# A change to a kernel

A Trainium2 kernel in Tile. Each change is traced through the code before it is run; then its result is given, and at the end why.

## The inputs

From the reference program:

~~~python
D_MODEL = 1024
BATCH = 1
SEQ = 256
DEPTH = 2
HEAD_DIM = 64
N_MIXERS = 2
MOBA_HEADS = 16
MOBA_BLOCK = 256
MOBA_TOPK = 3
MOBA_Q_CHUNK = 32
DIL_GROUPS = ((128, 1), (512, 4), (2048, 16))
DIL_HEADS_PER_GROUP = 4
DIL_HEADS = DIL_HEADS_PER_GROUP * len(DIL_GROUPS)
DIL_BLOCK = 128
D_FF = 4 * D_MODEL
ROPE_THETA = 10000.0
LN_EPS = 1e-5
DEEPNORM_ALPHA = (2.0 * DEPTH) ** 0.25
DEEPNORM_BETA = (8.0 * DEPTH) ** -0.25
N_LAYERS_A = (DEPTH + N_MIXERS - 1) // N_MIXERS
N_LAYERS_B = DEPTH // N_MIXERS
kernel_name = "hybrid_moba_dilated_sqrelu_deepnorm"
_drawn_inputs = setup_inputs
def setup_inputs(seed: int = 0) -> dict:
    key = jax.random.key(seed)
    ks = jax.random.split(key, 12)
    f32 = jnp.float32
    moba_w = MOBA_HEADS * HEAD_DIM
    dil_w = DIL_HEADS * HEAD_DIM
    x = jax.random.normal(ks[0], (BATCH, SEQ, D_MODEL), f32)
    moba_w_qkv = jax.random.normal(ks[1], (N_LAYERS_A, D_MODEL, 3 * moba_w), f32) * D_MODEL ** -0.5
    moba_w_o = jax.random.normal(ks[2], (N_LAYERS_A, moba_w, D_MODEL), f32) * (moba_w ** -0.5 * DEEPNORM_BETA)
    dil_w_qkv = jax.random.normal(ks[3], (N_LAYERS_B, D_MODEL, 3 * dil_w), f32) * D_MODEL ** -0.5
    dil_w_o = jax.random.normal(ks[4], (N_LAYERS_B, dil_w, D_MODEL), f32) * (dil_w ** -0.5 * DEEPNORM_BETA)
    mlp_w_in = jax.random.normal(ks[5], (DEPTH, D_MODEL, D_FF), f32) * D_MODEL ** -0.5
    mlp_w_out = jax.random.normal(ks[6], (DEPTH, D_FF, D_MODEL), f32) * (D_FF ** -0.5 * DEEPNORM_BETA)
    ln_mix_g = 1.0 + 0.02 * jax.random.normal(ks[7], (DEPTH, D_MODEL), f32)
    ln_mix_b = 0.02 * jax.random.normal(ks[8], (DEPTH, D_MODEL), f32)
    ln_mlp_g = 1.0 + 0.02 * jax.random.normal(ks[9], (DEPTH, D_MODEL), f32)
    ln_mlp_b = 0.02 * jax.random.normal(ks[10], (DEPTH, D_MODEL), f32)
    return {"x": x, "moba_w_qkv": moba_w_qkv, "moba_w_o": moba_w_o,
            "dil_w_qkv": dil_w_qkv, "dil_w_o": dil_w_o,
            "mlp_w_in": mlp_w_in, "mlp_w_out": mlp_w_out,
            "ln_mix_g": ln_mix_g, "ln_mix_b": ln_mix_b,
            "ln_mlp_g": ln_mlp_g, "ln_mlp_b": ln_mlp_b}
def setup_inputs(seed=0):
    import zlib
    import numpy as np
    out = dict(_drawn_inputs(seed))
    spreads = {}
    factors = {}
    for name, (base, spread) in spreads.items():
        noise = np.random.default_rng([zlib.crc32(name.encode()), seed]).standard_normal(out[name].shape)
        drawn = base * np.exp(spread * noise) if base else spread * noise
        out[name] = __import__('jax').numpy.asarray(drawn.astype(out[name].dtype))
    for name, factor in factors.items():
        out[name] = (out[name] * factor).astype(out[name].dtype)
    return out
~~~

## The kernel

This version passes the check below. Parts that the changes do not touch are left out, as marked.

~~~python
from contextlib import ExitStack
import concourse.bass as bass
import concourse.tile as tile
from concourse import mybir
from concourse._compat import with_exitstack
F32 = mybir.dt.float32
F32R = mybir.dt.float32r
BF16 = mybir.dt.bfloat16
AF = mybir.ActivationFunctionType
ALU = mybir.AluOpType
P = 128
S = 256
# ... lines 13 to 19 left out
DEPTH = 2
ALPHA = (2.0 * DEPTH) ** 0.25
# ... lines 22 to 24 left out
HUGE = 3.0e38
# ... lines 26 to 28 left out
ADD_ENG = "DVE"
ORDER0 = "qk-0 qk-1 x-0 v-0 s-0 x-1 qk-2 o-0 s-1 g-0 qk-3 o-1 s-2 b-0 s-3 v-1 t-2 p-3"
HEAD1 = '00'
STEPS = (
    "f1 p2 n42 p3 n53 p4 n64 p5 n75 p6 n86 p7 n97 p8 na8 p9 nb9 pa nca pb ndb pc nec pd nfd pe De z O0 O1 Of",
    "f1 p2 n42 p3 n53 p4 n64 p5 n75 p6 n86 p7 n97 p8 na8 p9 nb9 pa nca pb ndb pc nec pd nfd pe De z O0 O1 Of",
# ... lines 35 to 54 left out
STAGE_PARTS = (
    ((1, 3, NFIRST), ("DVE", "ACT", "ACT"), ((0, 1, "SP"), (2, 3, "ACT"))),
    ((2, NFIRST), ("DVE", "ACT"), ((0, 1, "SP"), (2, 2, "ACT"))),
# ... lines 58 to 62 left out
BEGIN = {"SP": 0.74, "DVE": 0.86, "ACT": 0.76, "POOL": 1.2, "PE": 0.78}
LAT = 0.14
LATS = {("DVE", "DVE"): 0.12, ("DVE", "POOL"): 0.2}
PE_OUT, PE_IN = 0.25, 0.4
PE_COLD = 5.3
ISSUE, FETCH = 0.47, 1.27
# ... lines 69 to 82 left out
class Buf:
# ... lines 84 to 95 left out
    def half(self, i, dtype):
        if (i, dtype) not in self.halves:
            self.halves[i, dtype] = self.pool.at([P, 512], dtype, self.tag, self.place, f"{self.name}_{i}_{dtype.name}", 2048 * i)
        return self.halves[i, dtype]
# ... lines 100 to 105 left out
    def bits(self):
        if "bits" not in self.halves:
            self.halves["bits"] = self.pool.at(self.shape, F32R, self.tag, self.place, self.name + "_bits")
        return self.halves["bits"]
# ... lines 110 to 116 left out
class Op:
    __slots__ = ("n", "eng", "cost", "fn", "preds", "succs", "bufs", "due", "wait", "ready", "end", "xfer", "early", "ahead")
class Plan:
    def __init__(self):
        self.ops = []
        self.caps = {}
        self.queue = {}
        self.first = {}
        self.reused = []
    def buf(self, pool, shape, dtype, tag, cap, name):
        b = Buf(pool, shape, dtype, tag, name)
        self.caps[tag] = cap
        q = self.queue.setdefault(tag, [])
# ... lines 130 to 134 left out
    def op(self, eng, cost, fn, reads=(), writes=(), xfer=0.0, early=0.0, ahead=0.0):
        o = Op()
        o.n, o.eng, o.cost, o.fn, o.xfer = len(self.ops), eng, cost, fn, xfer
        o.early, o.ahead = early, ahead
        o.preds, o.succs, o.bufs = set(), [], set()
        for group, is_write in ((reads, False), (writes, True)):
            for item in group:
                b, key = item if isinstance(item, tuple) else (item, None)
                o.bufs.add(b)
                for k, st in b.state.items():
                    if key is None or k is None or k == key:
                        if st[0] is not None:
                            o.preds.add(st[0])
                        if is_write:
                            o.preds.update(st[1])
                st = b.state.setdefault(key, [None, []])
                if is_write:
                    if key is None:
                        b.state = {None: [o, []]}
                    else:
                        st[0], st[1] = o, []
                else:
                    st[1].append(o)
        o.preds.discard(o)
        for p in o.preds:
            p.succs.append(o)
        for b in o.bufs:
            b.left += 1
            b.ops.append(o)
        self.ops.append(o)
        return o
    def order(self):
# ... lines 167 to 177 left out
        after = {}
# ... lines 179 to 182 left out
        for o in reversed(self.ops):
# ... lines 184 to 189 left out
            if o.due is None:
                o.due = t - o.early
# ... lines 192 to 205 left out
        def start_of(o):
# ... lines 207 to 213 left out
            for tag, bs in need.items():
                q = self.queue[tag]
# ... lines 216 to 226 left out
        while len(done) < total:
            best = None
            for e in engines:
# ... lines 230 to 234 left out
                s, o = min((x for x in lst if x[0] <= first), key=lambda x: (x[1].due + (x[1].cost if x[1].eng != "PE" and x[0] < BURST else 0.0), x[1].n))
# ... lines 236 to 251 left out
            for b in o.bufs:
                if not b.held:
                    b.place = min(slots[b.tag])[1]
                    slots[b.tag].remove(min(slots[b.tag]))
                    self.queue[b.tag].remove(b)
# ... lines 257 to 275 left out
        done.sort(key=lambda x: x[:2])
# ... lines 277 to 284 left out
PLACES = {
    "bst": (0, 96), "mx": (192, 32), "sm": (320, 32), "mv": (448, 32), "rstd": (544, 32), "w": (640, 4096),
# ... lines 287 to 329 left out
LAST_SPANS = (
    ("POOL", 0, 128, (0,), "ACT"), ("DVE", 128, 384, (0,), "SP"), ("DVE", 512, 384, (1, 2), "SP"),
    ("DVE", 896, 128, (2,), "ACT"),
)
PATIENT = {'DVE': 0.1, 'ACT': 0.1}
# ... lines 335 to 358 left out
):
# ... lines 360 to 366 left out
    ps_pool = ctx.enter_context(tc.tile_pool(name="ps", bufs=1, space=bass.MemoryType.PSUM))
# ... lines 368 to 382 left out
    def act(n, aps=0, sbuf=False):
        return n / 1200 + (0.093 if sbuf else 0.055) + 0.093 * aps
    def dve(n, aps=0, fast=False):
        return n / (1920 if fast else 960) + 0.07 + 0.06 * aps
    def dma(dst, src, reads=(), writes=(), nbytes=0, eng="SP"):
        queue = nc.sync if eng == "SP" else nc.scalar
        op(eng, ISSUE, lambda: queue.dma_start(dst(), src), reads, writes, xfer=nbytes)
    def split(n, src, hi, lo, r, whi, wlo, sbuf=False, hi_eng="ACT"):
        if hi_eng == "ACT":
            op("ACT", act(n, sbuf=sbuf), lambda: nc.scalar.activation(hi(), src(), AF.Copy), r, whi)
        else:
            op("DVE", dve(n), lambda: nc.vector.tensor_copy(hi(), src()), r, whi)
        op(
            "DVE", dve(n),
            lambda: nc.vector.tensor_tensor(lo(), src(), f32(hi()), op=ALU.subtract), list(r) + list(whi), wlo,
# ... lines 398 to 408 left out
    class Half:
# ... lines 410 to 416 left out
        def bits(self):
            return self.b.bits[:, self.i * 512 : self.i * 512 + 512]
    def load_w(src, n=1024):
        w = W()
        w.hi, w.lo = w_tile(), w_tile()
        dma(lambda: w.lo.raw[:, :n], src[:, :n], (), [(w.lo, 0)], P * n * 4)
        split(
            n, lambda: w.lo.raw[:, :n], lambda: w.hi.t[:, :n], lambda: w.lo.t[:, :n],
            [(w.lo, 0)], [(w.hi, 0)], [(w.lo, 0)], sbuf=True,
# ... lines 426 to 428 left out
    class Stage:
        def __init__(self, kt):
            self.kt, self.raw, self.hi, self.lo = kt, home(), w_tile(), w_tile()
# ... lines 432 to 437 left out
            for first, last, eng in loads:
                if (kt, first) in BEHIND:
                    n = BEHIND[kt, first]
                    c = slice(self.parts[first][0], self.parts[first][0] + n)
                    op("DVE", dve(n), lambda c=c: nc.vector.memset(self.raw.t[:, c], 0.0), (), [(self.raw, first)])
# ... lines 443 to 449 left out
            for i, (c0, c1) in list(enumerate(self.parts))[1:]:
                src = slice(c0, c1)
                split(
                    c1 - c0, lambda src=src: self.raw.t[:, src], lambda src=src: self.hi.t[:, src],
                    lambda src=src: self.lo.t[:, src], [(self.raw, i)], [(self.hi, i)], [(self.lo, i)], sbuf=True,
                    hi_eng=self.engines[i - 1],
                )
        def load(self, c0, c1, keys, eng):
            c = slice(c0, c1)
# ... lines 459 to 462 left out
        def part(self, j):
            return next(i for i, (c0, c1) in enumerate(self.parts) if c0 <= S + j * P < c1)
        def mms(self, ps, j, term):
            kt, hi, lo = self.kt, self.hi, self.lo
            c = slice(S + j * P, S + j * P + P)
            w, parts = ((hi, (0,)), (hi, (1,)), (lo, (0,)), (hi, (0, 1)))[term]
            side = slice(0, 512) if len(parts) == 2 else slice(S, 512) if (term if FIRST_WIDE else j % 2) else slice(0, S)
# ... lines 470 to 489 left out
    op("DVE", 0.07, lambda: nc.vector.memset(expo.t, -0.5), (), [expo])
    op("DVE", 0.07, lambda: nc.vector.memset(warm.t[:, 0:1], 1.0), (), [(warm, 0)])
# ... lines 492 to 514 left out
    def load_row(i, src):
        t = home()
        def go():
            for c in (slice(0, 512), slice(512, D)):
                nc.sync.dma_start(t.t[:, c], src[i].partition_broadcast(P)[:, c])
        if src is lnb:
            op("SP", ISSUE, go, (), [t], xfer=P * D * 4 * 1.6)
# ... lines 522 to 528 left out
    def mm_wstat_wide(tiles):
        def go_hi(ps, w, kt):
            both = xs[kt // 4].t[:, kt % 4, :, :].rearrange("p h s -> p (h s)")
            mm(ps.t, w.hi.t[:, kt * P : (kt + 1) * P], both, kt == 0, False)
        def go_lo(ps, w, kt):
            mm(ps.t[:, S:], w.lo.t[:, kt * P : (kt + 1) * P], xs[kt // 4].t[:, kt % 4, 0, :], False, kt == KT - 1)
        for ps, w in tiles:
            for kt in range(KT):
                op("PE", 0.2275, lambda a=(ps, w, kt): go_hi(*a), [(w.hi, 0)] + xk(kt, (0, 1)), [ps])
        for ps, w in tiles:
            for kt in range(KT):
                op("PE", 0.12, lambda a=(ps, w, kt): go_lo(*a), [(w.lo, 0)] + xk(kt, (0, 1)), [ps])
    def mm_xstat(ps, ws, m, n, late, ahead=0.0):
        t = slice(m * P, (m + 1) * P)
        per = 1024 // n
        def go(kt, terms, first, last):
            w = ws[kt // per]
            c = slice((kt % per) * n, (kt % per + 1) * n)
            for i, (x_part, w_part) in enumerate(terms):
                mm(
                    ps.t[:, :n], xs[kt // 4].t[:, kt % 4, x_part, t], (w.hi, w.lo)[w_part].t[:, c],
# ... lines 550 to 552 left out
        for terms, first, last in ((((0, 0), third[::-1]), True, False), ((third,), False, True)):
            for kt in range(KT):
                w = ws[kt // per]
                op(
                    "PE", len(terms) * (n / 2400 + 0.0135),
                    lambda kt=kt, terms=terms, first=first, last=last: go(kt, terms, first, last),
                    [((w.hi, w.lo)[i], 0) for i in {t[1] for t in terms}]
# ... lines 560 to 564 left out
    class Cells:
        def __init__(self):
            self.small = list(CELLS)
            self.big = list(BIG)
            self.half = []
        def take(self, dtype, wide=False):
            if wide and not self.half and self.big:
                tag = self.big.pop(0)
                b = mk([P, 1024], F32R, *tag)
                self.half = [(b, 0, tag), (b, 512, None)]
            if wide and self.half:
                b, c0, tag = self.half.pop(0)
# ... lines 577 to 588 left out
    def blocks(hi, lo, n):
        (h, hc, hk), (l, lc, lk) = hi, lo
# ... lines 591 to 594 left out
    def split_to(src, hi, lo, n):
        (t, c0, keys), (h, hc, hk), (l, lc, lk) = src, hi, lo
        split(n, part(t, c0, n), part(h, hc, n), part(l, lc, n), [(t, k) for k in keys], [(h, hk)], [(l, lk)], sbuf=True)
    def spare():
        return mk([P, 512], F32R, "ta", NTA), 0, 0
    def duo_sums(u, cells):
        t, c0, _ = u
# ... lines 602 to 604 left out
        def minus():
            two = lambda ap: ap.rearrange("p (i c) -> p i c", i=2)
            nc.vector.tensor_tensor(
                two(s.t[:, :S]), two(t.t[:, c0 + P : c0 + 3 * P]),
                t.t[:, c0 + 3 * P : c0 + 4 * P].unsqueeze(1).to_broadcast([P, 2, P]), op=ALU.subtract,
            )
        op("DVE", dve(S), minus, [(t, 0), (t, 1)], [(s, 0)])
        tt(P, r2, a22, s3, ALU.add, [(t, 0), (s, 0)], [(s, 1)])
        tt(P, s4, a12, r2, ALU.subtract, [(t, 0), (s, 1)], [(s, 2)])
# ... lines 614 to 619 left out
    def duo_head(pair, single, dma_sums):
        x = w_tile()
        hi, lo, q = single
        xk = [(x, 0), (x, 1)]
        h, l, raw = lambda: hi.half(q, F32R), lambda: lo.half(q, F32R), lambda: lo.half(q, F32)
        dma(lambda: x.raw, pair[:, :1024], (), xk, P * 1024 * 4)
        if dma_sums:
            if X0_ACT:
                op("ACT", act(512, 0, True), lambda: nc.scalar.activation(raw(), x.raw[:, :512], AF.Copy), xk[:1], [(lo, q)])
            else:
                dma(raw, pair[:, :512], (), [(lo, q)], P * 512 * 4)
            op(
                "POOL", 1.2, lambda: nc.gpsimd.dma_start(x.raw, pair[:, 512:1536], accum_op=ALU.add), xk, xk,
                xfer=P * 1024 * 8,
            )
            split(512, raw, h, l, [(lo, q)], [(hi, q)], [(lo, q)], sbuf=True)
        else:
            split(512, lambda: x.raw[:, :512], h, l, xk[:1], [(hi, q)], [(lo, q)], sbuf=True)
        return x, (h, l, [(hi, q), (lo, q)])
    def duo_rest(pair, x, dma_sums, y_dma):
# ... lines 640 to 651 left out
        if not dma_sums:
            tt(512, x0, x0, x1, ALU.add, xk, xk[:1])
            tt(512, x1, x1, y0, ALU.add, xk[1:] + yk[:1], xk[1:])
        if y_dma:
            op("POOL", 1.2, lambda: nc.gpsimd.dma_start(y0(), x0(), accum_op=ALU.add), yk[:1] + xk[:1], yk[:1], xfer=P * 512 * 8)
        else:
            tt(512, y0, y0, x0, ALU.add, yk[:1] + xk[:1], yk[:1])
        tt(512, y1, y1, y0, ALU.add, yk, yk[1:])
# ... lines 660 to 662 left out
    def begins(bank):
        fresh, bank.begun = not bank.begun, True
        return fresh
    def mm_duo(bank, a, w, last):
        ah, al, ak = a
        wh, wl, wk = w
        fresh = begins(bank)
        def go():
            for i, (x, y) in enumerate(((ah, wh), (ah, wl), (al, wh))):
                mm(bank.t, x(), y(), fresh and i == 0, last and i == 2)
        op("PE", 3 * (512 / 2400 + 0.0135), go, ak + wk, [bank])
    def rows_of(ahi, alo, j):
        def get(m):
            t = slice(m * P, (m + 1) * P)
            return (lambda: ahi.t[:, j, t]), (lambda: alo.t[:, j, t]), [(ahi, (j, m)), (alo, (j, m))]
        return get
    def mm_rows(pieces, item, m, behind=()):
# ... lines 680 to 682 left out
        def go():
            a, b = ah(), al()
            for (acc, c0, n), begin in zip(pieces, fresh):
                mm(acc.t[:, :n], a, w.hi.t[:, c0 : c0 + n], begin, False)
                mm(acc.t[:, :n], a, w.lo.t[:, c0 : c0 + n], False, False)
            for acc, c0, n in pieces:
                mm(acc.t[:, :n], b, w.hi.t[:, c0 : c0 + n], False, last)
        op(
            "PE", 3 * sum(p[2] / 2400 + 0.0135 for p in pieces), go,
            [(w.hi, 0), (w.lo, 0), *ak, *behind], [p[0] for p in pieces],
        )
    def tt(n, out_ap, a, b, alu, r, w, eng="DVE", extra=0.0):
        if eng == "DVE":
            op("DVE", dve(n) + extra, lambda: nc.vector.tensor_tensor(out_ap(), a(), b(), op=alu), r, w)
        else:
            op("POOL", n / 480 + 0.17, lambda: nc.gpsimd.tensor_tensor(out_ap(), a(), b(), op=alu), r, w)
    def stt(n, aps, dst, a, s, b, o0, o1, r, w):
        op(
            "DVE", dve(n, aps),
            lambda: nc.vector.scalar_tensor_tensor(dst(), a(), s(), b(), op0=o0, op1=o1), r, w,
        )
    def rotate(xy, ropet):
# ... lines 705 to 709 left out
        for half, ps in enumerate(xy):
# ... lines 711 to 713 left out
            if isinstance(ps, list):
                for i, bank in enumerate(ps):
                    c = slice(i * S, i * S + S)
                    op("ACT", act(S), lambda c=c, b=b, bank=bank: nc.scalar.activation(b.t[:, c], bank.t[:, S:], AF.Copy),
                       [bank], [(b, i)])
                    tt(S, lambda c=c, b=b: b.t[:, c], lambda bank=bank: bank.t[:, :S], lambda c=c, b=b: b.t[:, c], ALU.add,
                       [bank, (b, i)], [(b, i)])
                src = b
            for dst, i in ((a, half), (b, 1 - half)) if src is b else ((b, 1 - half), (a, half)):
                tt(512, lambda dst=dst: pair(dst.t), lambda src=src: pair(src.t), lambda i=i: table(i), ALU.mult,
# ... lines 724 to 727 left out
        for i, (a, b, alu) in enumerate(((xc, ys, ALU.subtract), (yc, xs_, ALU.add))):
            tt(512, lambda a=a: a.t, lambda a=a: a.t, lambda b=b: b.t, alu, [a, b], [a])
            hi, lo = mk([P, 512], F32R, f"q{i}hi", 1), mk([P, 512], F32R, f"q{i}lo", 1)
            split(512, lambda a=a: a.t, lambda hi=hi: hi.t, lambda lo=lo: lo.t, [a], [hi], [lo], sbuf=True)
            out.append((hi, lo))
# ... lines 733 to 738 left out
    for st in stages:
        todo = sorted((st.kt + j > 0, term, j) for term in ((1, 2) if FIRST_WIDE and st.kt else range(3)) for j in range(NFIRST))
        for _, term, j in todo:
            st.mms(first_ps[j if FIRST_WIDE else j // 2], j, 3 if FIRST_WIDE and st.kt and term == 1 else term)
            if st.kt == term == j == 0:
                idle(384, [(st.hi, 1), (xs[0], (0, 0, 0))])
    turns = {"score": 0, "prob": 0}
    def score(qk, spans, more=None):
        banks = [psum("tp") for _ in range(4)]
        def go():
            off = 0
            for m, keys in spans:
                n = keys.stop - keys.start
                for t in range(3):
                    for i, part in enumerate(qk):
                        for h, ps in enumerate(banks):
                            r = slice(32 * h, 32 * h + 32)
# ... lines 756 to 783 left out
    def mask_min(n, dst, src, mask, init, accum, r, w):
        op(
            "DVE", n / 960 + 0.076,
            lambda: nc.vector.tensor_tensor_reduce(
                out=dst(), in0=src(), in1=mask(), scale=-SCALE, scalar=init(), op0=ALU.add, op1=ALU.min,
# ... lines 789 to 792 left out
    def exps(n, e, bias, total, r, w):
        op(
            "ACT", act(n, 2, True),
            lambda: nc.scalar.activation(e(), e(), AF.Exp, bias=bias(), scale=-1.0, accum_out=total()), r, w,
        )
    def recip(sm):
        op("DVE", 0.08, lambda: nc.vector.reciprocal(sm.t, sm.t), [sm], [sm])
    def scale_by(n, e, s, r, w, layer):
        if SCALE_ACT[layer]:
            op("ACT", act(n, 1, True), lambda: nc.scalar.activation(e(), e(), AF.Copy, scale=s()), r, w)
        else:
            op("DVE", dve(n, 1, True), lambda: nc.vector.tensor_scalar(e(), e(), s(), None, op0=ALU.mult), r, w)
    def transposes(ps, pairs, r, ahead=None):
# ... lines 806 to 810 left out
    halves = (slice(0, P), slice(P, S))
    def copy_out(n, ps, tag):
        t = mk([P, 512], F32, tag, NTA if tag == "ta" else 2)
        op("ACT", act(n), lambda: nc.scalar.activation(t.t[:, :n], ps.t[:, :n], AF.Copy), [ps], [t])
        return t
    def weigh(o, v, vc, pt, n, c0, start, stop):
        for h in range(2):
            c = slice(vc + 64 * h, vc + 64 * h + 64)
            mm(o.t[64 * h : 64 * h + 64, c0 : c0 + n], v.t[:, c], pt(h), start, stop)
    def attn_out(o, c0, ahi, alo, j, src, key=None):
        keys = [(j, 0), (j, 1)]
        c = slice(c0, c0 + S)
        view = (lambda ap: ap.rearrange("p (a b c) -> p a b c", a=4, b=4)) if src else (lambda ap: ap)
        split(
            S, (lambda: o.t[:, c].rearrange("p (c b a) -> p a b c", a=4, b=4)) if src else (lambda: o.t[:, c]),
            lambda: view(ahi.t[:, j, :]), lambda: view(alo.t[:, j, :]), [(o, key)],
            [(ahi, k) for k in keys], [(alo, k) for k in keys],
        )
    def pv_causal(pairs, v, cols, ahi, alo, js, tag, homes=("pt0", "pt1")):
        pt0 = []
        for p0, p1, r0, r1 in pairs:
            t0 = psum("tp")
            transposes(
                t0,
                [(h * S, p0[h]) for h in range(2)] + [(h * S + P, lambda h=h, p1=p1: p1[h]()[:, 0:P]) for h in range(2)],
# ... lines 836 to 839 left out
        transposes(
            t1, [((2 * i + h) * P, lambda h=h, p1=x[1]: p1[h]()[:, P:S]) for i, x in enumerate(pairs) for h in range(2)],
# ... lines 842 to 845 left out
        def go():
            for i, c in enumerate(cols):
                weigh(o, v[0], c, lambda h: pt0[i].t[:, h * S : (h + 1) * S], S, i * S, True, False)
                weigh(o, v[1], c, lambda h: pt1.t[:, (2 * i + h) * P : (2 * i + h + 1) * P], P, i * S + P, False, True)
        def after():
            for i, j in enumerate(js):
# ... lines 852 to 854 left out
    def pv_unit(e, vs, ahi, alo, tag, homes=("pt0", "pt1")):
        r = [k for row in e for t in row for k in t.keys]
        pts = []
        for kb in range(2):
            t = psum("tp")
            transposes(
                t, [(h * S + m * P, lambda h=h, m=m, kb=kb: e[m][h].bits[:, kb * P : (kb + 1) * P])
# ... lines 862 to 864 left out
        for gi in (1, 2):
            t = psum("tp")
            c0 = P + gi * P
            transposes(
                t, [(h * S + m * P, lambda h=h, m=m, c0=c0: e[m][h].bits[:, c0 : c0 + P])
                    for h in range(2) for m in range(2)], r,
            )
            pts.append(copy_out(512, t, homes[gi - 1]))
        o = [psum(tag) for _ in range(2)]
        def part(gi):
            v, vc = vs[gi]
            if gi == 0:
                for kb in range(2):
                    weigh(o[0], v[kb], vc, lambda h: pts[kb].t[:, h * S : (h + 1) * S], S, 0, kb == 0, kb == 1)
            else:
                for m in range(2):
                    weigh(
                        o[gi // 2], v[m], vc, lambda h: pts[gi + 1].t[:, h * S + m * P : h * S + (m + 1) * P], P,
                        gi % 2 * S + m * P, True, True,
                    )
        def go():
            for gi in range(NG):
                part(gi)
        def after():
            for gi in range(NG):
                attn_out(o[gi // 2], gi % 2 * S, ahi, alo, gi, False)
        turns["prob"] += 1
        return Visit(1.72, go, [k for v, _ in vs for t in v for k in t.keys] + pts, o, after)
    def evac_v(ps, n, b, m):
        v = Half(b, m)
        op("ACT", act(n), lambda: nc.scalar.activation(v.t[:, :n], ps.t[:, :n], AF.Copy), [ps], v.keys)
        return v
    def act_tiles():
        return mk([P, 4, S], F32R, "ahi", 3), mk([P, 4, S], F32R, "alo", 3)
    def ln_stats(st, ns, guarded=False):
        mv = mk([P, 2], F32, "mv", 3)
        rs = mk([P, 2], F32, "rstd", 3)
        op("DVE", 0.24, lambda: nc.vector.bn_aggr(mv.t, st.t[:, :ns, :]), [st], [mv])
        if guarded:
            op("POOL", 0.98, lambda: nc.gpsimd.tensor_tensor(rs.t[:, 1:2], mv.t[:, 1:2], expo.t, op=ALU.pow),
               [mv, expo], [(rs, 1)])
            return mv, rs
        op("DVE", 0.07, lambda: nc.vector.tensor_scalar(rs.t[:, 0:1], mv.t[:, 1:2], EPS, None, op0=ALU.add),
           [mv], [(rs, 0)])
        op("POOL", 0.98, lambda: nc.gpsimd.tensor_tensor(rs.t[:, 1:2], rs.t[:, 0:1], expo.t, op=ALU.pow),
           [(rs, 0), expo], [(rs, 1)])
        return mv, rs
    def guard(st, i):
        op("DVE", 0.07, lambda: nc.vector.tensor_scalar(st.t[:, i, 2:3], st.t[:, i, 2:3], D * EPS, None, op0=ALU.add),
# ... lines 914 to 927 stand in the diff
                   [(z, k)], [(st, i)])
        guard(st, 2)
        op("DVE", dve(S), lambda: nc.vector.bn_stats(st.t[:, 3, :], extra.t[:, :S]), [extra], [(st, 3)])
        mv, rs = ln_stats(st, 4, True)
        for n, keys in ((768, (0, 1)), (S, (2,))):
            c = slice(768, D) if n == S else slice(0, 768)
            src = (lambda: extra.t[:, :S]) if n == S else (lambda c=c: z.t[:, c])
            stt(n, 1, lambda c=c: z.t[:, c], src, lambda: mv.t[:, 0:1], lambda c=c: g.t[:, c], ALU.subtract, ALU.mult,
                [extra if n == S else (z, k) for k in keys] + [mv, g], [(z, k) for k in keys])
        for eng, c0, n, keys, queue in LAST_SPANS:
            c = slice(c0, c0 + n)
            r, w = [(z, k) for k in keys] + [(rs, 1)], [(z, ("out", c0))]
            if eng == "POOL":
                op("ACT", act(n, 1, True), lambda c=c: nc.scalar.activation(z.t[:, c], z.t[:, c], AF.Copy, scale=rs.t[:, 1:2]), r, w)
                op("POOL", 0.1 + n / 320, lambda c=c: nc.gpsimd.tensor_tensor(z.t[:, c], z.t[:, c], b.t[:, c], op=ALU.add), w + [b], w)
# ... lines 943 to 949 stand in the diff
        st = mk([P, 4, 6], F32, "bst", 2)
# ... lines 951 to 973 stand in the diff
                keys = [(n * 4 + j, m) for j in range(4)]
                split(
                    512, lambda ps=ps: ps.t.rearrange("p (j s) -> p j s", j=4), lambda n=n: xs[n].t[:, :, 0, t],
                    lambda n=n: xs[n].t[:, :, 1, t], [ps], [(xs[n], (0, *k)) for k in keys],
                    [(xs[n], (1, *k)) for k in keys],
                )
    def new_acc():
        return [[(psum("acc"), n * 512, 512) for n in range(2)] for _ in range(2)]
    def out_and_ln(acc, items, ntail, gb, last, between, alpha=ALPHA):
        k = len(items) - ntail
        for item in items[:k]:
            for m in range(2):
                mm_rows(acc[m], item, m)
        for m in range(2):
            if last and m == 1:
                left, right = acc[m][0][0], acc[m][1][0]
                extra, c0 = psum("tp"), 512 + S
                z = xtok[1]
                ones = nc.const_aps.tensor
                begun = right.begun
                def claim():
                    op(
                        "PE", 0.11,
                        lambda: mm(extra.t[:, :S], ones(1.0, [P, P], BF16), ones(1.0, [P, S], BF16), True, False), [right], [extra],
                    )
                if begun:
                    claim()
                for n, item in enumerate(items[k:]):
                    mm_rows([(right, 512, S)], item, m)
# ... lines 1003 to 1012 stand in the diff
                extra.begun = True
                for item in items[k:]:
                    mm_rows([(extra, c0, S)], item, m, [left])
                ln_last(left, right, extra, gb, alpha)
                continue
            for piece in acc[m]:
                for item in items[k:]:
                    mm_rows([piece], item, m)
            if m == 1 and between:
                between()
            ln_half([p[0] for p in acc[m]], m, gb, last, AHEAD["turn"][m], alpha)
    def relu_sq(ps, u, i, eng):
        t, c0, _ = u
        h = part(t, c0 + i * S, S)
        op("ACT", act(S), lambda: nc.scalar.activation(h(), ps.t[:, S:], AF.Copy), [ps], [(t, i)])
        tt(S, h, lambda: ps.t[:, :S], h, ALU.add, [ps, (t, i)], [(t, i)])
        if not i:
            return
        both = [(t, 0), (t, 1)]
        c = part(t, c0, 512)
        if eng == "A":
            op("ACT", act(512, 0, True), lambda: nc.scalar.activation(c(), c(), AF.Relu), both, both)
            op("ACT", act(512, 0, True), lambda: nc.scalar.activation(c(), c(), AF.Square), both, both)
        else:
            stt(512, 0, c, c, lambda: 0.0, c, ALU.max, ALU.mult, both, both)
    def relu_sq_tok(ps, m, ahi, alo):
        r = mk([P, 512], F32, "ta", NTA)
        op("ACT", act(512), lambda: nc.scalar.activation(r.t, ps.t, AF.Relu), [ps], [r])
        op("ACT", act(512, 0, True), lambda: nc.scalar.activation(r.t, r.t, AF.Square), [r], [r])
        pt = psum("tp")
        transposes(pt, [(j * P, lambda j=j: r.bits[:, j * P : (j + 1) * P]) for j in range(4)], [r], AHEAD["square"])
        t = slice(m * P, (m + 1) * P)
        keys = [(j, m) for j in range(4)]
        split(
            512, lambda: pt.t.rearrange("p (j s) -> p j s", j=4), lambda: ahi.t[:, :, t], lambda: alo.t[:, :, t],
            [pt], [(ahi, k) for k in keys], [(alo, k) for k in keys],
        )
    class Mlp:
        def __init__(self, i, last):
            self.i, self.last = i, last
            self.nx = NX[i]
        def head(self):
            i, nx = self.i, self.nx
            self.ws = [[load_w(win[i][c * 4 + j]) for j in range(4)] for c in range(nx)]
            self.chunks = {c: act_tiles() for c in range(nx)}
            self.half(0)
        def half(self, m):
            ps = [psum("tp") for _ in range(self.nx)]
            for c in range(self.nx):
                mm_xstat(ps[c], self.ws[c], m, 512, "x", AHEAD["head"][m])
            for c in range(self.nx):
                relu_sq_tok(ps[c], m, *self.chunks[c])
        def rest(self, between):
            i, nx, chunks = self.i, self.nx, self.chunks
            self.half(1)
            acc = [[None, None], [None, None]]
            def bank(m, n):
# ... lines 1070 to 1081 left out
            def ready(p):
                u, homes = held[p]
                kind = kinds[p]
                if kind in "oO":
                    hi, lo = homes if kind == "O" else (spare(), spare())
                    split_to((*u[:2], (0, 1)), hi, lo, 512)
                    h, l = blocks(hi, lo, 4), None
# ... lines 1089 to 1094 left out
            def firsts(pairs, tag):
                loads = [load_w(win[i][2 * p + k]) for p in pairs for k in (1, 0)]
                size = 1 if tag == "acc" else len(loads)
                for at in range(0, len(loads), size):
                    tiles = [(psum(tag), w) for w in loads[at : at + size]]
                    mm_wstat_wide(tiles)
                    for k, (ps, _) in enumerate(tiles, at):
                        p, half = pairs[k // 2], k % 2
                        n = {"O": 2, "S": 4, "D": 4}.get(kinds[p], 0)
                        if not half:
# ... lines 1105 to 1108 left out
                        relu_sq(ps, held[p][0], half, SQUARES[i][p])
                        if half and n:
# ... lines 1111 to 1119 left out
                    gets = held[p]
                    cells.give(taken[p])
                return gets
            def do_out(p, late):
                for k, get in enumerate(do_pair(p)):
                    final = len(tail) == ntail - 1
                    item = (get, load_w(wout[i][p][:, k * 1024 : k * 1024 + 1024]), final)
                    if late:
                        tail.append(item)
                    else:
                        for m in range(2):
                            mm_rows([bank(m, n) for n in range(2)], item, m)
            heads = {}
            def ahead(p):
                if p not in heads:
                    q = len(heads) % 2
                    if not q:
                        single[0] = [w_tile(), w_tile()]
                    heads[p] = duo_head(wout[i][p], (*single[0], q), kinds[p] == "D")
            def do_duo(p):
                for _ in duos(p):
                    pass
            def duos(p):
                left[0] -= 1
                if not prods:
                    prods.extend(psum("tp") for _ in range(4))
                ahead(p)
                x, w1 = heads[p]
                a11, a12, a22, s1, s2, s3, s4 = do_pair(p)
                w2, w3, w4, w5, w6, w7 = duo_rest(wout[i][p], x, kinds[p] == "D", "%x" % p in Y_DMA[i])
                final = not left[0]
                for k, (b, a, w) in enumerate((
                    (bank(0, 0)[0], a12, w2), (bank(0, 1)[0], s4, w3), (prods[0], a11, w1), (prods[1], s1, w5),
                    (prods[3], s3, w7), (prods[2], s2, w6), (bank(1, 0)[0], a22, w4),
                )):
                    if k == DUO_CUT:
                        yield
                    mm_duo(b, a, w, final and b in prods)
                yield
            def do_mixed(p, q):
                a, b = firsts((p,), "acc"), duos(q)
                for x in MIX:
                    next(a if x == "f" else b)
                for _ in a:
                    pass
                for _ in b:
                    pass
            def combine():
                p1, p5, p6, p7 = prods
# ... lines 1169 to 1184 stand in the diff
                if step == GB_AT:
                    gb = load_gb(2 * i + 1)
                if step == MASK_AT and i == 0:
                    ropes.append(const(rope1, [P, 2, S], "ropet"))
                    late["m1"] = m1 = home()
                    dma(lambda: m1.t.rearrange("p (m c) -> p m c", m=2), mask1, (), [m1], P * 1024 * 4)
                if step[0] == "f":
                    do_first((2 * c, 2 * c + 1), "tp")
                elif step[0] == "g":
                    do_first((c,), "acc")
                elif step[0] == "p":
                    ahead(c)
                elif step[0] in "mn":
                    do_mixed(c, int(step[2], 16))
                elif step[0] in "oO":
                    do_out(c, late_)
                elif step[0] in "sSD":
                    do_duo(c)
                else:
                    combine()
                    late_ = True
            for m in range(2):
                for n in range(2):
                    bank(m, n)
            out_and_ln(acc, tail, len(tail), gb, self.last, between, 1.0)
    def layer0(between):
        attn = [act_tiles() for _ in range(2)]
        V = [None, None]
        def do_v(n):
            ws = [load_w(wv0[n * 4 + j]) for j in range(4)]
            if n == 0:
                late["m0"] = m0 = home()
                dma(lambda: m0.t[:, :S], mask0, (), [m0], P * S * 4)
                raw, late["ident"] = mk([P, 512], F32, "ta", NTA), mk([P, P], F32R, "ident", 1)
                dma(lambda: raw.t[:, :P], ident_in, (), [raw], P * P * 4)
                op("ACT", act(P, 0, True), lambda: nc.scalar.activation(late["ident"].t, raw.t[:, :P], AF.Copy), [raw], [late["ident"]])
            V[n], b = [], home()
            for m in range(2):
                ps = psum("tp" if n == m == 0 else "acc")
                mm_xstat(ps, ws, m, 512, "w")
                V[n].append(evac_v(ps, 512, b, m))
        def softmax(qk, more):
            banks = score(qk, [(1, slice(0, S)), (0, slice(0, P))], more)
            m0 = late["m0"]
            def mask(c):
                return m0.t[:, c]
            pairs = []
            for a in range(2):
                e = home()
                st = mk([P, 4], F32, "mx", 4)
                sm = mk([P, 4], F32, "sm", 4)
                regs = []
                for h in range(2):
                    bank = banks[2 * a + h]
                    regs.append((e, slice(S + h * S, S + (h + 1) * S), bank, slice(0, S), slice(0, S), 2 * h + 1, S))
                    regs.append((e, slice(h * P, (h + 1) * P), bank, slice(S, S + P), slice(P, S), 2 * h, P))
                for e, c, s, sc, mc, i, n in regs:
                    mask_min(
                        n, lambda e=e, c=c: e.t[:, c], lambda s=s, sc=sc: s.t[:, sc], lambda mc=mc: mask(mc),
                        lambda: HUGE, lambda st=st, i=i: st.t[:, i : i + 1], [s, m0], [(e, i), (st, i)],
                    )
                    exps(
                        n, lambda e=e, c=c: e.t[:, c], lambda st=st, i=i: st.t[:, i : i + 1],
                        lambda sm=sm, i=i: sm.t[:, i : i + 1], [(st, i), (e, i)], [(e, i), (sm, i)],
# ... lines 1249 to 1251 left out
            for e, sm, regs in pairs:
# ... lines 1253 to 1255 left out
                p0 = [lambda h=h, e=e: e.bits[:, h * P : (h + 1) * P] for h in range(2)]
                p1 = [lambda h=h, e=e: e.bits[:, S + h * S : S + (h + 1) * S] for h in range(2)]
                out.append((p0, p1, [(e, 0), (e, 2)], [(e, 1), (e, 3)]))
            return out
        def project(g):
            def half(i):
                j = 4 * g + 2 * i
                if j < NFIRST:
                    return lambda: first_ps[j : j + 2] if FIRST_WIDE else first_ps[j // 2]
                return lambda: proj_wide([load_w(wqk0[j + t - NFIRST]) for t in range(2)])
            return rotate([half(0), half(1)], ropes[0])
# ... lines 1267 to 1301 left out
        ps = psum("acc")
# ... lines 1303 to 1307 left out
    def layer1(between):
# ... lines 1309 to 1311 left out
        for step, a in (x.split("-") for x in ORDER1.split()):
# ... lines 1313 to 1323 left out
            elif step == "s":
# ... lines 1325 to 1333 left out
                banks = score(qk.pop(gi), [(m, slice(0, S)) for m in range(2)], visits.pop(0) if visits else None)
                done = []
                for bank, head in zip(banks, HEADS1[4 * gi : 4 * gi + 4]):
                    g, u, h = head // 4, head % 4 // 2, head % 2
                    e, st, sm = units[u]
                    n, c0 = (S, 0) if g == 0 else (P, P + g * P)
                    for m in range(2):
                        i = 2 * h + m
                        off = m * S + (m * P if g else 0)
                        mask_min(
                            n, lambda t=e[m][h], c0=c0, n=n: t.t[:, c0 : c0 + n],
                            lambda bank=bank, off=off, n=n: bank.t[:, off : off + n],
                            lambda m=m, c0=c0, n=n: m1.t[:, m * 512 + c0 : m * 512 + c0 + n],
                            lambda st=st, g=g, i=i: HUGE if g == 0 else st.t[:, g - 1, i : i + 1],
                            lambda st=st, g=g, i=i: st.t[:, g, i : i + 1],
                            [bank, m1] + ([(st, (g - 1, i))] if g else []), [e[m][h].keys[g], (st, (g, i))],
# ... lines 1350 to 1352 left out
                for u, h in done:
                    e, st, sm = units[u]
                    for m in range(2):
                        t, i = e[m][h], 2 * h + m
                        exps(
                            512, lambda t=t: t.t, lambda st=st, i=i: st.t[:, NG - 1, i : i + 1],
                            lambda sm=sm, i=i: sm.t[:, i : i + 1], [*t.keys, (st, (NG - 1, i))], [*t.keys, (sm, i)],
                        )
                for u, h in done:
                    e, st, sm = units[u]
                    c = slice(2 * h, 2 * h + 2)
                    k = [(sm, 2 * h + m) for m in range(2)]
                    op("DVE", 0.08, lambda sm=sm, c=c: nc.vector.reciprocal(sm.t[:, c], sm.t[:, c]), k, k)
# ... lines 1366 to 1393 left out
def _layout(inputs):
# ... lines 1395 to 1433 left out
    for i in range(DEPTH):
        for p, kind in enumerate(kinds_of(i)):
# ... lines 1436 to 1451 left out
    for m in range(2):
        tt = perm[m * P : (m + 1) * P, None]
        c0 = 0
        for win, dil in ((128, 1), (512, 4), (2048, 16)):
            ss = perm[None, :] if dil == 1 else perm[None, m * P : (m + 1) * P]
            dist = tt - ss
# ... lines 1458 to 1470 left out
    data = _layout(inputs)
# ... lines 1472 to 1486 left out
~~~

## The check

Each version is built for the chip and then run in the instruction-level simulator with its race detector on. The run must end, and the outputs must be finite and agree with the reference within bounds. A version can fail by a data race, a semaphore race, a deadlock, NaN or inf, wrong values, a read of memory that it has not written, or a refusal by the build. The simulator fills memory that was never written with NaN and refuses most reads of bytes that still belong to an earlier tile. Tile gives a tile its slot at its first write; tiles of one tag take their slots in the order in which the code first writes them, while other ready work may be reordered; a deadlock over slots is found when the kernel is built.

## Change 1, to the kernel above

~~~diff
--- before.py
+++ after.py
@@ -914,14 +914,14 @@
            [(st, i)], [(st, i)])
     def store(z, m, c, key, early, eng="SP"):
         queue = nc.sync if eng == "SP" else nc.scalar
-        op(eng, ISSUE, lambda: queue.dma_start(out[m * P : (m + 1) * P, c], z.t[:, c]), [(z, key)], (), early=early)
+        op(eng, ISSUE, lambda: queue.dma_start(out[m * P : (m + 1) * P, c], z()), [key], (), early=early)
     def ln_last(left, right, extra, gb, alpha):
         g, b = gb
         z = xtok[1]
         st = mk([P, 4, 6], F32, "bst", 2)
         for bank, c0, n, k in ((right, 512, S, 1), (left, 0, 512, 0)):
             c = slice(c0, c0 + n)
-            stt(n, 0, lambda c=c: z.t[:, c], lambda c=c: z.t[:, c], lambda: alpha, lambda bank=bank, n=n: bank.t[:, :n],
+            stt(n, 0, lambda c=c: z.t[:, c], lambda c0=c0, n=n: z.half(c0 // 512, F32)[:, :n], lambda: alpha, lambda bank=bank, n=n: bank.t[:, :n],
                 ALU.mult, ALU.add, [(z, k), bank], [(z, k)])
             for i in range(c0 // S, (c0 + n) // S):
                 op("DVE", dve(S), lambda i=i: nc.vector.bn_stats(st.t[:, i, :], z.t[:, i * S : (i + 1) * S]),
@@ -943,7 +943,8 @@
             else:
                 stt(n, 1, lambda c=c: z.t[:, c], lambda c=c: z.t[:, c], lambda: rs.t[:, 1:2], lambda c=c: b.t[:, c],
                     ALU.mult, ALU.add, r + [b], w)
-            store(z, 1, c, ("out", c0), -c0 / 512, queue)
+            store(lambda c=c: z.t[:, c], 1, c, (z, ("out", c0)), -c0 / 512, queue)
+    halved = set()
     def ln_half(banks, m, gb, last, ahead, alpha):
         g, b = gb
         z = xtok[m]
@@ -951,23 +952,26 @@
         prev = []
         for n, bank in enumerate(banks):
             c = slice(n * 512, (n + 1) * 512)
-            stt(512, 0, lambda c=c: z.t[:, c], lambda c=c: z.t[:, c], lambda: alpha, lambda bank=bank: bank.t,
+            zn = lambda n=n: z.half(n, F32)
+            stt(512, 0, zn, zn if (m, n) in halved else lambda c=c: z.t[:, c], lambda: alpha, lambda bank=bank: bank.t,
                 ALU.mult, ALU.add, [(z, n), bank] + prev, [(z, n)])
-            op("DVE", dve(512), lambda n=n, c=c: nc.vector.bn_stats(st.t[:, n, :], z.t[:, c]), [(z, n)], [(st, n)])
+            op("DVE", dve(512), lambda n=n: nc.vector.bn_stats(st.t[:, n, :], z.half(n, F32)), [(z, n)], [(st, n)])
             prev = [(st, n)]
+            halved.add((m, n))
         mv, rs = ln_stats(st, 2)
         for n in range(2):
             c = slice(n * 512, (n + 1) * 512)
-            stt(512, 1, lambda c=c: z.t[:, c], lambda c=c: z.t[:, c], lambda: mv.t[:, 0:1], lambda c=c: g.t[:, c],
+            zn = lambda n=n: z.half(n, F32)
+            stt(512, 1, zn, zn, lambda: mv.t[:, 0:1], lambda c=c: g.t[:, c],
                 ALU.subtract, ALU.mult, [(z, n), mv, g], [(z, n)])
-            stt(512, 1, lambda c=c: z.t[:, c], lambda c=c: z.t[:, c], lambda: rs.t[:, 1:2], lambda c=c: b.t[:, c],
+            stt(512, 1, zn, zn, lambda: rs.t[:, 1:2], lambda c=c: b.t[:, c],
                 ALU.mult, ALU.add, [(z, n), (rs, 1), b], [(z, n)])
             if last:
-                store(z, m, c, n, 8.0 - n)
+                store(zn, m, c, (z, n), 8.0 - n)
             else:
                 ps = psum("tp")
                 transposes(
-                    ps, [(j * P, lambda k=n * 4 + j: z.bits[:, k * P : (k + 1) * P]) for j in range(4)], [(z, n)],
+                    ps, [(j * P, lambda n=n, j=j: z.half(n, F32R)[:, j * P : (j + 1) * P]) for j in range(4)], [(z, n)],
                     ahead,
                 )
                 t = slice(m * P, (m + 1) * P)
@@ -1003,10 +1007,10 @@
                     if not n and not begun:
                         claim()
                 if begun:
-                    stt(S, 0, lambda: extra.t[:, :S], lambda: z.t[:, c0:], lambda: alpha, lambda: right.t[:, S:],
+                    stt(S, 0, lambda: extra.t[:, :S], lambda: z.half(1, F32)[:, S:], lambda: alpha, lambda: right.t[:, S:],
                         ALU.mult, ALU.add, [(z, 1), right], [extra])
                 else:
-                    op("ACT", act(S, 0, True), lambda: nc.scalar.activation(extra.t[:, :S], z.t[:, c0:], AF.Copy, scale=alpha),
+                    op("ACT", act(S, 0, True), lambda: nc.scalar.activation(extra.t[:, :S], z.half(1, F32)[:, S:], AF.Copy, scale=alpha),
                        [(z, 1)], [extra])
                 for item in items[k:]:
                     mm_rows(acc[m][:1], item, m, [right])
@@ -1169,16 +1173,15 @@
                 z0, z1 = xtok
                 t = mk([P, 512], F32, "ta", NTA)
                 w = lambda x: (lambda: x.t)
-                lo, hi = slice(0, 512), slice(512, 1024)
                 op("ACT", act(512), lambda: nc.scalar.activation(t.t, p1.t, AF.Copy), [p1], [t])
-                stt(512, 0, lambda: z0.t[:, lo], lambda: z0.t[:, lo], lambda: ALPHA, w(p1), ALU.mult, ALU.add, [(z0, 0), p1], [(z0, 0)])
+                stt(512, 0, lambda: z0.half(0, F32), lambda: z0.half(0, F32), lambda: ALPHA, w(p1), ALU.mult, ALU.add, [(z0, 0), p1], [(z0, 0)])
                 tt(512, w(t), w(p6), w(t), ALU.subtract, [p6, t], [t])
-                stt(512, 0, lambda: z0.t[:, hi], lambda: z0.t[:, hi], lambda: ALPHA, w(t), ALU.mult, ALU.add, [(z0, 1), t], [(z0, 1)])
-                tt(512, lambda: z0.t[:, hi], lambda: z0.t[:, hi], w(p5), ALU.subtract, [(z0, 1), p5], [(z0, 1)])
+                stt(512, 0, lambda: z0.half(1, F32), lambda: z0.half(1, F32), lambda: ALPHA, w(t), ALU.mult, ALU.add, [(z0, 1), t], [(z0, 1)])
+                tt(512, lambda: z0.half(1, F32), lambda: z0.half(1, F32), w(p5), ALU.subtract, [(z0, 1), p5], [(z0, 1)])
                 tt(512, w(t), w(p7), w(t), ALU.subtract, [p7, t], [t])
-                for n, (c, alu) in enumerate(((lo, ALU.add), (hi, ALU.subtract))):
-                    stt(512, 0, lambda c=c: z1.t[:, c], lambda c=c: z1.t[:, c], lambda: ALPHA, w(t), ALU.mult, alu, [(z1, n), t], [(z1, n)])
-                tt(512, lambda: z1.t[:, hi], lambda: z1.t[:, hi], w(p5), ALU.subtract, [(z1, 1), p5], [(z1, 1)])
+                for n, alu in enumerate((ALU.add, ALU.subtract)):
+                    stt(512, 0, lambda n=n: z1.half(n, F32), lambda n=n: z1.half(n, F32), lambda: ALPHA, w(t), ALU.mult, alu, [(z1, n), t], [(z1, n)])
+                tt(512, lambda: z1.half(1, F32), lambda: z1.half(1, F32), w(p5), ALU.subtract, [(z1, 1), p5], [(z1, 1)])
             late_ = False
             for step in steps:
                 c = int(step[1], 16) if len(step) > 1 else 0
~~~

### Trace

1. The hunks in order.
- `store` takes a view getter `z()` and a full key in place of `z.t[:, c]` and `(z, key)`.
- `ln_last`: the first `stt` reads `z.half(c0 // 512, F32)[:, :n]` and still writes `z.t[:, c]`; its `store` call is adapted.
- `halved = set()` is new. `ln_half` writes and reads `z.half(n, F32)`; its first `stt` reads `z.t[:, c]` only while `(m, n)` is not in `halved`. The transposes read `z.half(n, F32R)` in place of `z.bits`.
- `out_and_ln`: both `extra` seeds read `z.half(1, F32)[:, S:]` in place of `z.t[:, c0:]`.
- `combine`: all accesses to `z0`, `z1` go through `half(0, F32)` and `half(1, F32)`.
No pool, tag count or PSUM bank changes; the buffers touched are `xtok[0]` and `xtok[1]`, each [128, 1024] fp32.

2. What a half is. `half` returns `self.pool.at([P, 512], dtype, self.tag, self.place, f"{self.name}_{i}_{dtype.name}", 2048 * i)`, cached under `(i, dtype)`. Half 0 covers bytes 0 to 2047 of the partition row, half 1 bytes 2048 to 4095; 512 × 4 = 2048 agrees. Each `(i, dtype)` has its own name: `_0_float32`, `_1_float32`, `_0_float32r`, `_1_float32r`, all distinct from the name behind `z.t`. The body of `pool.at` is left out.

3. Indices. `c0 = 512 + S = 768`, so `z.t[:, 768:]` equals column 256 onward of half 1, which is `z.half(1, F32)[:, S:]`. In `ln_last`, `(right, 512, S, 1)` gives half 1 columns 0 to 255, that is 512 to 767; `(left, 0, 512, 0)` gives half 0 whole. The old transpose source `k = n * 4 + j`, columns `k * 128`, equals half n at `j * 128`: n = 1, j = 3 gives 896 to 1023 both ways. `half(...)` already returns a view that `duo_head` uses whole. Every byte range is unchanged.

4. Closures and the set. `zn = lambda n=n: ...` binds n at definition. `(m, n) in halved` is evaluated while the plan is traced, before `halved.add((m, n))`. The order of calls is layer 0 mixer norm (m = 0, 1), layer 0 MLP norm, layer 1 mixer norm, last MLP norm with `ln_half` for m = 0 and `ln_last` for m = 1. Only the first two calls read `z.t`, which the input load wrote (that load is left out). In the second loop each `store(zn, ...)` captures that trip's `zn` as its argument.

5. Name by name, the fp32 halves. First `ln_half`, n = 0: reads `z.t[:, 0:512]`, writes `_0_float32`; n = 1 the same for `_1_float32`. The read and the write are one element-aligned VectorE `scalar_tensor_tensor` with one PSUM input, so each element is read before it is replaced. `bn_stats` and both normalising `stt` then read the half that was just written under that name. `combine` runs after the mixer norm of its layer, so `z0.half` and `z1.half` have a writer. In `out_and_ln` the `extra` seed reads `_1_float32` columns 256 to 511, written by `combine`. These reads all have a writer under their own name.

6. `ln_last` going back to `z.t`. Trip 1 reads `_1_float32[:, :256]` and writes `z.t[:, 512:768]`; trip 2 reads `_0_float32` and writes `z.t[:, 0:512]`. Columns 768 to 1023 of `z.t` are written by the `stt` whose source is `extra.t[:, :S]`, under key `(z, 2)`. Could that write pass the seed's read of `_1_float32[:, S:]`, under another name and key `(z, 1)`? The seed writes `extra`, the matmuls accumulate on `extra`, `bn_stats` reads it into `(st, 3)`, and `mv` feeds that `stt`; the data chain puts the write after the read. `LAST_SPANS` covers 0-127, 128-511, 512-895, 896-1023, every column rewritten as `z.t` before it is read, and the stores read `z.t`.

7. The new name `z.half(n, F32R)`. Who writes `_0_float32r` or `_1_float32r` of `xtok[m]`? `ln_half` writes `zn`, the F32 half; `combine` writes F32 halves; `ln_last` writes `z.t`. No printed line writes the F32R half. The first read is the transpose at n = 0, j = 0 of the first `ln_half`, columns 0 to 127. By name alone this is a read of a tile with no writer.

8. Testing that against how names behave in this kernel. `bits` is built by the same call, `self.pool.at(self.shape, F32R, self.tag, self.place, self.name + "_bits")`, a separate name never written in any printed line. `relu_sq_tok` writes `r.t` and transposes `r.bits`; the old `ln_half` wrote `z.t` and transposed `z.bits`. So here a transpose may read an F32R alias at the same place after an fp32 write filled it, with order kept. The name string alone therefore does not decide whether such a read is accepted. `duo_head` shows the half pair directly: `raw` is `lo.half(q, F32)`, `l` is `lo.half(q, F32R)`; `split` reads `raw` and writes `l`, at the same offset `2048 * q`. That shows the two dtypes over one range, though there each name has its own writer, so it does not by itself close the question.

9. The new pair has the relation of `t` to `bits`: `_n_float32` and `_n_float32r` share tag, place, shape [128, 512] and offset `2048 * n`, and differ only in dtype and name. The change would have broken that relation had it kept `z.bits` (whole shape) against half writes; the line `z.half(n, F32R)[:, j * P : (j + 1) * P]` matches the extent of the last writer, `stt(512, 1, zn, zn, lambda: rs.t[:, 1:2], ...)`. The plan edge is kept as well: the transposes list `[(z, n)]` as read, and that `stt` writes `(z, n)`, so they are emitted after it. How `pool.at` treats the two dtypes is left out; the printed lines give the same extent, the same bytes and the same emission order.

10. Write after read on the halves. The next writer of half n is `combine` on VectorE, after TensorE's transposes read it. Key `(z, n)` orders them in the plan, and in data `p1` comes from matmuls on `xs`, which `split` fills from the transposes' `ps`. The overwrite cannot start before the reads finish.

11. Legality and neighbours. The transpose operand is float32r in SBUF as before; VectorE operands are fp32 starting at partition 0; the store DMA is fp32 to fp32 with no cast, [128, 512] onto `out[..., c]`. No instruction is added or removed, and plan keys and costs are identical, so the emission order stands. No space is added, since halves sit at `self.place`.

12. Weighing. Byte ranges, arithmetic and plan keys are unchanged, and each move between `z.t` and a half happens inside one instruction that reads the old name and writes the new one (steps 5, 6). The riskiest new access is the transpose read of `z.half(n, F32R)`, which has no writer under that exact name. It stands as the old transpose read of `z.bits` did: the bytes are filled first under an fp32 name, here by the last `stt` on `zn` under key `(z, n)`, and a transpose reads them. The forecast is a pass, with that read as the remaining risk.

Verdict before the run: it passes the check (chance of passing: 66 in 100).

### Result

The version passed the check. It also gave the right result on a Trainium2 chip.

## Why change 1 passed

A near version read memory that it had not written, or went out of bounds:

~~~text
RuntimeError: Attempt to read data for sbuf tensor tok_60_0_float32_1438 (id: 229) accessed memory that's potentially conflicting with
  - tok_60_162 (line 375, id: 35)
~~~

From that version to this one:

~~~diff
--- before.py
+++ after.py
@@ -922,5 +922,5 @@
         for bank, c0, n, k in ((right, 512, S, 1), (left, 0, 512, 0)):
             c = slice(c0, c0 + n)
-            stt(n, 0, lambda c=c: z.t[:, c], lambda c=c: z.t[:, c], lambda: alpha, lambda bank=bank, n=n: bank.t[:, :n],
+            stt(n, 0, lambda c=c: z.t[:, c], lambda c0=c0, n=n: z.half(c0 // 512, F32)[:, :n], lambda: alpha, lambda bank=bank, n=n: bank.t[:, :n],
                 ALU.mult, ALU.add, [(z, k), bank], [(z, k)])
             for i in range(c0 // S, (c0 + n) // S):
@@ -945,4 +945,5 @@
                     ALU.mult, ALU.add, r + [b], w)
             store(lambda c=c: z.t[:, c], 1, c, (z, ("out", c0)), -c0 / 512, queue)
+    halved = set()
     def ln_half(banks, m, gb, last, ahead, alpha):
         g, b = gb
@@ -953,8 +954,9 @@
             c = slice(n * 512, (n + 1) * 512)
             zn = lambda n=n: z.half(n, F32)
-            stt(512, 0, zn, zn, lambda: alpha, lambda bank=bank: bank.t,
+            stt(512, 0, zn, zn if (m, n) in halved else lambda c=c: z.t[:, c], lambda: alpha, lambda bank=bank: bank.t,
                 ALU.mult, ALU.add, [(z, n), bank] + prev, [(z, n)])
             op("DVE", dve(512), lambda n=n: nc.vector.bn_stats(st.t[:, n, :], z.half(n, F32)), [(z, n)], [(st, n)])
             prev = [(st, n)]
+            halved.add((m, n))
         mv, rs = ln_stats(st, 2)
         for n in range(2):
@@ -1006,8 +1008,8 @@
                         claim()
                 if begun:
-                    stt(S, 0, lambda: extra.t[:, :S], lambda: z.t[:, c0:], lambda: alpha, lambda: right.t[:, S:],
+                    stt(S, 0, lambda: extra.t[:, :S], lambda: z.half(1, F32)[:, S:], lambda: alpha, lambda: right.t[:, S:],
                         ALU.mult, ALU.add, [(z, 1), right], [extra])
                 else:
-                    op("ACT", act(S, 0, True), lambda: nc.scalar.activation(extra.t[:, :S], z.t[:, c0:], AF.Copy, scale=alpha),
+                    op("ACT", act(S, 0, True), lambda: nc.scalar.activation(extra.t[:, :S], z.half(1, F32)[:, S:], AF.Copy, scale=alpha),
                        [(z, 1)], [extra])
                 for item in items[k:]:
~~~

The change keeps every byte range and alters only the name under which `xtok[m]` is accessed. The rule comes from the message and the check: a read under one tile's name of bytes that still belong to another tile at that place is refused. The passing version shows one exception: here the transposes may read a float32r alias of bytes that an fp32 tile wrote. `half` builds a separately named tile over the same `self.place`, so half 0 and the whole tile share bytes 0 to 2047.

The weakest place is the first `ln_half` call. Nothing has yet written `z.half(0, F32)`; the bytes belong to the whole tile. The near version had `stt(512, 0, zn, zn, ...)` there, reading the half before its first write. Its message names that pair: `tok_60_0_float32_1438` read against `tok_60_162`.

The line that keeps it right is `zn if (m, n) in halved else lambda c=c: z.t[:, c]`, with `halved.add((m, n))` after it. The first visit to each `(m, n)` reads `z.t` and writes the half; later visits read the half.

The mirror case is at the end. After `combine` the halves own the bytes, so `ln_last` and both `extra` seeds read `z.half(...)`. The near version read `z.t` there; that would likely be refused too (not run, the earlier refusal came first).

The bytes are the same under either name, so the refusal likely concerns the checker only.

The trace in hindsight. Steps 4 and 5 decided it: `halved` sends the first read of each `(m, n)` to `z.t`, and every later fp32 half read has a writer under its own name. Step 6 covered the return to `z.t`. Step 12 is false in one clause: not every move between `z.t` and a half happens inside one instruction, because columns 768 to 1023 go through `extra`, as step 6 itself says: the seed reads `z.half(1, F32)[:, S:]` and a later `stt` writes `z.t` from `extra.t`. Step 10 holds only after a mixer norm: after layer 0's MLP norm the next writer of a half is layer 1's `ln_half`, not `combine`. Neither slip touches the verdict.

Step 12 ranked the `z.half(n, F32R)` transpose read as the riskiest access; the near version failed instead on the first fp32 half read. The pass settles the doubt of steps 7 to 9: that float32r read was accepted after fp32 writes of the same extent. Steps 2, 8 and 9 rested on the left-out `pool.at`, step 4 on the left-out input load.

To carry over. When a change moves a buffer's accesses onto separately named alias tiles over the same place, follow the calls in order and check that each read uses the name that last wrote those bytes (or is, as here, a transpose's read through a float32r alias), above all at the first use of the new name and at the return to the old one.
